# A change to a kernel

A Trainium2 kernel in Tile. Each change is traced through the code before it is run; then its result is given, and at the end why.

## The inputs

From the reference program:

~~~python
D_MODEL = 2048
BATCH = 1
SEQ = 256
DEPTH = 1
N_DIFF_HEADS = 8
DIFF_QK_DIM = 64
DIFF_V_DIM = 2 * DIFF_QK_DIM
N_DSA_HEADS = 8
DSA_HEAD_DIM = 128
N_IDX_HEADS = 16
IDX_DIM = 64
INDEX_TOPK = 256
D_FF = ((8 * D_MODEL // 3 + 255) // 256) * 256
ROPE_THETA = 500000.0
ROPE_FRACTION = 4
Q_BLOCK = 128
ADA_CHUNKS = 6
RMS_EPS = 1e-6
DIFF_Q = N_DIFF_HEADS * 2 * DIFF_QK_DIM
DIFF_K = N_DIFF_HEADS * 2 * DIFF_QK_DIM
DIFF_V = N_DIFF_HEADS * DIFF_V_DIM
DSA_Q = N_DSA_HEADS * DSA_HEAD_DIM
DSA_K = DSA_HEAD_DIM
DSA_V = DSA_HEAD_DIM
IDX_Q = N_IDX_HEADS * IDX_DIM
IDX_K = IDX_DIM
IDX_W = N_IDX_HEADS
PROJ_SIZES = (DIFF_Q, DIFF_K, DIFF_V, DSA_Q, DSA_K, DSA_V, IDX_Q, IDX_K, IDX_W)
PROJ_TOTAL = sum(PROJ_SIZES)
MIX_WIDTH = DIFF_V + N_DSA_HEADS * DSA_HEAD_DIM
N_HEADS = 16
QK_NOPE_DIM = 128
ROPE_DIM = 64
V_HEAD_DIM = 128
Q_LORA_RANK = 512
KV_LORA_RANK = 512
MLA_WIDTH = N_HEADS * V_HEAD_DIM
CONV_WIDTH = D_MODEL
CONV_K = 3
ROPE_THETA_2 = 10000.0
BLOCK_Q = 128
def setup_inputs(seed=0):
    out = dict(first_inputs(seed))
    for name, value in second_inputs(seed + 1).items():
        if name != "x":
            out[name + "_2"] = value
    return out
def setup_inputs(seed=0):
    import zlib
    import numpy as np
    out = dict(_drawn_inputs(seed))
    spreads = {}
    factors = {'lambda_q1': 8.0, 'q_a_norm_g_2': 8.0, 'kv_a_norm_g_2': 8.0, 'post_norm_g_2': 4.022}
    for name, (base, spread) in spreads.items():
        noise = np.random.default_rng([zlib.crc32(name.encode()), seed]).standard_normal(out[name].shape)
        drawn = base * np.exp(spread * noise) if base else spread * noise
        out[name] = __import__('jax').numpy.asarray(drawn.astype(out[name].dtype))
    for name, factor in factors.items():
        out[name] = (out[name] * factor).astype(out[name].dtype)
    return out
~~~

## The kernel

This version passes the check below. Parts that the changes do not touch are left out, as marked.

~~~python
import math
from collections import deque
from contextlib import ExitStack
import concourse.bass as bass
import concourse.tile as tile
from concourse import mybir
from concourse._compat import with_exitstack
F32 = mybir.dt.float32
R32 = mybir.dt.float32r
BF = mybir.dt.bfloat16
I32 = mybir.dt.int32
AF = mybir.ActivationFunctionType
OP = mybir.AluOpType
AX = mybir.AxisListType
P = 128
D = 2048
EPS = 1e-6
NEG = -1.0e30
TWO_PI = 2.0 * math.pi
MAGIC = 12582912.0
CW1 = 6.28125
CW2 = 0.0019350051879882812
CW3 = 3.0199159819e-07
PI_LO = 3.1415925
N_RAW = 4
N_SPLIT = 4
# ... lines 27 to 33 stand in the diff
class Handle:
    def __init__(self):
        self.done = False
@with_exitstack
def kernel_body(ctx: ExitStack, tc: tile.TileContext, a, freq, out):
    nc = tc.nc
    ctx.enter_context(nc.allow_low_precision("operands split exactly into two parts"))
    cst = ctx.enter_context(tc.tile_pool(name="cst", bufs=1))
    bigp = ctx.enter_context(tc.tile_pool(name="big", bufs=1))
    rawp = ctx.enter_context(tc.tile_pool(name="raw", bufs=N_RAW))
    whp = ctx.enter_context(tc.tile_pool(name="wh", bufs=N_SPLIT))
    wlp = ctx.enter_context(tc.tile_pool(name="wl", bufs=N_SPLIT))
    wk = ctx.enter_context(tc.tile_pool(name="wk", bufs=4))
# ... lines 47 to 51 left out
    V, A, G = nc.vector, nc.scalar, nc.gpsimd
# ... lines 53 to 66 left out
    slots = deque(range(14))
    slot_of = {}
    def big(name, shape=(P, 8, 256), dt=F32):
        i = slots.popleft()
        t = bigp.tile(list(shape), dt, name=name, tag=f"b{i}")
        slot_of[name] = i
        return t
    def free(*names):
        for n in names:
            slots.append(slot_of.pop(n))
    def wtile(shape=(P, 512), dt=F32, tag="w", bufs=4, name="w"):
        return wk.tile(list(shape), dt, name=name, tag=tag, bufs=bufs)
    def hold(name="hold"):
        return wtile(tag="hold", bufs=2, name=name)
# ... lines 81 to 92 left out
    def tp_bank():
        if state["ada_free"]:
            state["flip"] = (state["flip"] + 1) % 3
            if state["flip"] == 0:
                return psx.tile([P, 512], F32, name="tpb", tag="ada")
# ... lines 98 to 110 left out
    def spawn(gen, name=None):
        h = Handle()
        if name is not None:
            H[name] = h
        e = [gen, clock["t"], h]
        if step_gen(e):
            bg.append(e)
        return h
# ... lines 119 to 129 left out
    def require(names, where):
        t0 = clock["t"]
        while not all(x in H and H[x].done for x in names):
            assert bg, (names, where)
            tick(True)
        if clock["t"] > t0:
            LOG.append((round(clock["t"] - t0, 1), names, where))
    def flush():
        while bg:
            tick(True)
# ... lines 140 to 149 stand in the diff
            while k < len(self.kcs):
                item = {"kind": "w", "grp": self, "kcs": self.kcs[k:k + 4]}
                for j in range(k, min(k + 4, len(self.kcs)), 2):
# ... lines 153 to 165 stand in the diff
                u["last"] = i
                for t in ts:
                    last[t] = i
            return [{"kind": "mm", "unit": u, "ts": ts, "ends": [t for t in ts if last[t] == i],
                     "fin": u["last"] == i} for i, (u, ts) in enumerate(seq)]
    def run(steps):
        items, units, seen = [], [], set()
        for s in steps:
            if s["kind"] == "mm":
                u = s["unit"]
                if id(u) not in seen:
                    seen.add(id(u))
                    u["idx"] = len(units)
                    units.append(u)
                    if "pos" not in u["item"]:
                        u["item"]["pos"] = len(items)
                        u["item"]["left"] = 0
                        items.append(u["item"])
                    u["item"]["left"] += 1
            elif s["kind"] == "ada":
                s["item"]["pos"] = len(items)
                s["item"]["left"] = 1
                items.append(s["item"])
        pos = {"dma": 0, "split": 0}
        unit_done = [False] * len(units)
        first_open = 0
        def pump_dma():
            while pos["dma"] < len(items):
                i = pos["dma"]
                if i >= N_RAW and items[i - N_RAW]["left"]:
                    return
                it = items[i]
                it["tile"] = rawp.tile([P, 2048], F32, name="raw", tag="raw")
# ... lines 199 to 205 stand in the diff
                else:
                    it["load"](it["tile"])
                pos["dma"] += 1
        def pump_split(cur):
            while pos["split"] < len(units):
                i = pos["split"]
                if i > cur + LOOK or i - N_SPLIT >= first_open:
                    return
                u = units[i]
                if u["item"]["pos"] >= pos["dma"]:
                    return
                g = u["grp"]
                m = len(u["kcs"])
                src = u["item"]["view"][:, u["off"]:u["off"] + m, :]
                wh = whp.tile([P, 2, 512], R32, name="wh", tag="wh")
                wl = wlp.tile([P, 2, 512], R32, name="wl", tag="wl")
                u["wh"], u["wl"] = wh, wl
                A.activation(wh[:, :m, :g.n], src, AF.Copy)
                V.tensor_sub(wl[:, :m, :g.n], src, wh[:, :m, :g.n])
                u["item"]["left"] -= 1
# ... lines 226 to 232 stand in the diff
                continue
# ... lines 234 to 242 stand in the diff
            g = u["grp"]
            if g.need is not None:
                require([x for t in ts for x in g.need(u["kcs"], t)], g.name)
            while pos["split"] <= u["idx"]:
                n0 = pos["split"]
                pump_dma()
                pump_split(u["idx"])
                assert pos["split"] > n0, g.name
            for i, kc in enumerate(u["kcs"]):
                for t in ts:
                    if t not in g.ps:
                        g.ps[t] = mm_bank()
                    hi, lo = g.lhs(kc, t)
                    o = g.ps[t][:, :g.n]
                    fs, ls = kc == g.kcs[0], kc == g.kcs[-1]
                    mi = T.matmul(o, hi, u["wh"][:, i, :g.n], start=fs, stop=False)
                    if fs and t == 0:
                        MARK.append((g.name, mi.ins.name))
                    T.matmul(o, hi, u["wl"][:, i, :g.n], start=False, stop=False)
                    T.matmul(o, lo, u["wh"][:, i, :g.n], start=False, stop=ls)
                if i + 1 < len(u["kcs"]):
                    tick()
            if s["fin"]:
                unit_done[u["idx"]] = True
                while first_open < len(units) and unit_done[first_open]:
                    first_open += 1
            pump_split(u["idx"])
            for t in s["ends"]:
                spawn(g.post(t, g.ps[t][:, :g.n]), f"{g.name}.{t}")
            tick()
    def merge(xs, ys, frac=1.0):
        res, j = [], 0
        nx = max(1, int(frac * len([x for x in xs if x["kind"] == "mm"])))
        i = 0
        for x in xs:
            res.append(x)
            if x["kind"] == "mm":
                i += 1
                while j < len(ys) and (j + 1) * nx <= i * len(ys) + 0:
                    res.append(ys[j])
# ... lines 283 to 285 left out
    def call(fn):
        return {"kind": "call", "fn": fn}
# ... lines 288 to 295 left out
    v1 = wtile(tag="P", bufs=3, name="v1")
# ... lines 297 to 305 left out
    x_t = []
    for t in range(2):
        xt = big(f"x{t}", (P, D))
# ... lines 309 to 311 left out
        x_t.append(xt)
# ... lines 313 to 317 left out
    V.tensor_scalar(negi, ident, NEG, None, op0=OP.mult)
# ... lines 319 to 356 left out
    def tables():
        v2 = wtile(tag="P", bufs=3, name="v2")[:, :P]
# ... lines 359 to 367 left out
        V.tensor_scalar(gdiff, col2[:, 8:9], 0.8, None, op0=OP.mult)
        for i, nm in enumerate(("positions", "positions_2")):
            G.dma_start(pos[:, 2 * i:2 * i + 2], a[nm].rearrange("o (t p) -> p (o t)", p=P),
# ... lines 371 to 381 left out
        for t in range(2):
            V.tensor_scalar(ang_[:, t * NF:t * NF + 24], fr[:, 0:24], posf[:, t:t + 1], None, op0=OP.mult)
            V.tensor_scalar(ang_[:, t * NF + 24:(t + 1) * NF], fr[:, 24:NF], posf[:, 2 + t:3 + t], None,
                            op0=OP.mult)
        yield 4
        for nm, quarter in (("sin", 0.0), ("cos", 0.25)):
            V.tensor_scalar(kk, ang, 1.0 / TWO_PI, quarter, op0=OP.mult, op1=OP.add)
            V.tensor_scalar(kk, kk, MAGIC, None, op0=OP.add)
            V.tensor_scalar(kk, kk, MAGIC, None, op0=OP.subtract)
            V.scalar_tensor_tensor(red, kk, -CW1, ang, op0=OP.mult, op1=OP.add)
# ... lines 392 to 398 left out
        for rot, (o, h, f) in ROPE.items():
# ... lines 400 to 402 left out
            V.tensor_scalar(rsin[:, :, o:o + h], sv, -1.0, None, op0=OP.mult)
# ... lines 404 to 406 left out
        for i, nm in enumerate(("lambda_q1", "lambda_q2", "lambda_k1", "lambda_k2")):
            ap = a[nm]
# ... lines 409 to 416 left out
        V.tensor_scalar(nlam, nlam, 0.2, None, op0=OP.subtract)
    def rstd_of(ssq, n, width, name="rstd"):
        k = ssq.shape[1]
        v = small(k, name + "v")
        V.tensor_scalar(v, ssq, 1.0 / width, EPS, op0=OP.mult, op1=OP.add)
# ... lines 422 to 426 left out
        V.tensor_reduce(r, s4, axis=AX.X, op=OP.add)
# ... lines 428 to 440 left out
    def mk_pair(name):
        return ([big(f"{name}h0", dt=R32), big(f"{name}h1", dt=R32)],
                [big(f"{name}l0", dt=R32), big(f"{name}l1", dt=R32)])
    def free_pair(name):
        free(f"{name}h0", f"{name}h1", f"{name}l0", f"{name}l1")
    def put_quad(pair, q, t, src, scale=None):
# ... lines 447 to 450 left out
        if scale is None:
            A.activation(h, src, AF.Copy)
            V.tensor_sub(l, src, h)
        else:
            A.activation(h, src, AF.Copy, scale=scale)
            V.scalar_tensor_tensor(l, src, scale, h, op0=OP.mult, op1=OP.subtract)
    def ada_item(load, use, after=lambda: None):
        return {"kind": "ada", "item": {"kind": "ada", "load": load, "use": use}, "after": after}
# ... lines 459 to 461 left out
    hid = {}
# ... lines 463 to 466 left out
    def ada_chunk(ci):
        k0, nk = CH[ci]
        w = nk * P
        per = 1024 // w
        st = {}
        def mk(i):
            def load(tl):
                v = tl.rearrange("p (s c n) -> p s c n", s=2, n=w)
                for s in range(2):
                    nc.sync.dma_start(v[:, s], w_ada[i * per * P:(i + 1) * per * P,
                                                     s * D + k0 * P:s * D + k0 * P + w]
                                      .rearrange("(c p) n -> p c n", p=P))
            def use(tl):
                if i == 0:
                    st["ps"] = psx.tile([P, 512], F32, name="ada", tag="ada")
                v = tl.rearrange("p (s c n) -> p s c n", s=2, n=w)
                for c in range(per):
                    kc = i * per + c
                    for s in range(2):
                        r = 32 * (s + 2 * (c % 2))
                        T.matmul(st["ps"][r:r + 32, :w], crep[:, kc, :], v[:, s, c, :],
                                 start=kc < 2, stop=kc >= 14, tile_position=(0, r),
                                 skip_group_check=True)
            def after():
                if (i + 1) * per == 16:
                    spawn(ada_chunk_fin(ci, st["ps"]), f"h{ci}")
            return ada_item(load, use, after)
        return [mk(i) for i in range(16 // per)]
    def ada_chunk_fin(ci, ps):
        k0, nk = CH[ci]
        w = nk * P
        sb = wtile(name="adasb")
        A.activation(sb[:, :w], ps[:, :w], AF.Copy)
        yield 3.0
        pb = quad_transpose(sb[:, :w])
# ... lines 502 to 509 left out
        for kc in range(k0, k0 + nk, 2):
            tl, j = nT[kc // 8], kc % 8
            for d in range(2):
                V.tensor_scalar(tl[:, j + d, :], tl[:, j + d, :], Acol[:, kc + d:kc + d + 1],
                                tcol[:, kc + d:kc + d + 1], op0=OP.mult, op1=OP.add)
            h = hid["hi"][kc // 8][:, j:j + 2, :]
            A.activation(h, tl[:, j:j + 2, :], AF.Copy)
            V.tensor_sub(hid["lo"][kc // 8][:, j:j + 2, :], tl[:, j:j + 2, :], h)
            yield 0
        if ci == 4:
            free("nT0", "nT1")
    def ada_full(which, fin):
        st = {}
        def mk(kc):
            def load(tl):
                nc.sync.dma_start(tl, w_ada[kc * P:(kc + 1) * P, which * D:(which + 1) * D])
            def use(tl):
                if kc == 0:
                    st["ps"] = psx.tile([P, 512], F32, name="ada", tag="ada")
# ... lines 529 to 532 left out
            def after():
                if kc == 15:
                    spawn(fin(st["ps"]), f"ada{which}")
            return ada_item(load, use, after)
        return [mk(kc) for kc in range(16)]
    def col_fin(dst, boff, scale_g=None):
        def gen(ps):
            sb = wtile(name="adasb")
            A.activation(sb, ps, AF.Copy)
            yield 5.0
            pb = quad_transpose(sb)
            d = dst.rearrange("p (j b) -> p b j", b=4)
            V.tensor_copy(d, pb[:, :, 0:P:32])
            V.tensor_add(dst, dst, col1[:, boff:boff + 16])
            if scale_g is not None:
                V.scalar_tensor_tensor(dst, dst, 1.0, col1[:, scale_g:scale_g + 16], op0=OP.add,
                                       op1=OP.mult)
        return gen
    def row_fin(name, which, gname):
        def gen(ps):
            br, gr = hold("br"), wtile(name="gr")
            for j in range(4):
                for dst, ap, o in ((br, a["b_ada"], which * D), (gr, a[gname], 0)):
# ... lines 556 to 564 stand in the diff
            for j in range(4):
                pb = tp_bank()
                T.matmul(pb, ident[:, 32 * j:32 * j + 1].to_broadcast([P, P]), br, start=True, stop=True)
                A.activation(hid[name][:, 512 * j:512 * (j + 1)], pb, AF.Copy)
                yield
            if which == 5:
# ... lines 571 to 586 stand in the diff
            V.tensor_scalar(xs, xs, r, None, op0=OP.mult)
            pb = quad_transpose(xs)
            d = nT[q // 2][:, 4 * (q % 2):4 * (q % 2) + 4, t * P:(t + 1) * P]
            if q % 4 == 3:
# ... lines 591 to 597 stand in the diff
        for t in range(2):
            acc[nm, t] = big(f"acc{nm}{t}", (P, D))
    def acc_ap(c0, n, t):
        return acc["ABC"[c0 // D], t][:, c0 % D:c0 % D + n]
    w_in = a["w_in"][0]
    def post_acc(c0, n, first):
        def post(t, ps):
            d = acc_ap(c0, n, t)
            if first:
                A.activation(d, ps, AF.Copy)
            elif t == 0:
                V.tensor_add(d, ps, d)
            else:
                w = wtile(name="pa")
                A.activation(w[:, :n], ps, AF.Copy)
# ... lines 613 to 620 left out
    def chunk_of(kc):
        return [i for i, (k0, nk) in enumerate(CH) if k0 <= kc < k0 + nk][0]
    def win_groups(cols, kcs, first, tag):
        s = []
        for c0, n in cols:
            g = Grp(f"win{c0}_{tag}", w_in, c0, n, kcs, lhs1, post_acc(c0, n, first),
                    need=lambda ks, t: [f"h{chunk_of(k)}" for k in ks])
# ... lines 628 to 630 left out
    def idx_gen():
        iqT = big("iqT")
        misc = hid["misc"]
        for t in range(2):
            rope(acc["C", t][:, 256:1344].rearrange("p (n d) -> p n d", d=64)[:, :, 0:16], 16, t)
            V.tensor_scalar(iws[:, t, :], acc["C", t][:, 1344:1360], 1.0 / 32.0, None, op0=OP.mult)
# ... lines 637 to 642 left out
            A.activation(zk[0:64, 0, t * P:(t + 1) * P], pb[0:64, :P], AF.Copy)
            A.activation(zk[64:128, 1, t * P:(t + 1) * P], pb[64:128, :P], AF.Copy)
            yield 2.0
            for q in range(2):
                pb = quad_transpose(acc["C", t][:, 256 + 512 * q:768 + 512 * q])
                A.activation(iqT[:, 4 * q:4 * q + 4, t * P:(t + 1) * P], pb, AF.Copy)
                yield 2.0
        I = misc[:, 256:768].rearrange("p (t k) -> p t k", t=2)
        live = {}
# ... lines 652 to 661 left out
            r = wtile(tag="P", bufs=3, name="rel")
            A.activation(r[:, :2 * nk], live[it][:, :2 * nk], AF.Relu)
            live[it] = r
        def s2(it):
            t, p = it
            nk = P * (t + 1)
            r = live.pop(it)
            d = I[:, t, :nk]
            for j in range(2):
                w = iws[:, t, 2 * p + j:2 * p + j + 1]
                x = r[:, j * nk:(j + 1) * nk]
                if p == 0 and j == 0:
                    V.tensor_scalar(d, x, w, None, op0=OP.mult)
                else:
                    V.scalar_tensor_tensor(d, x, w, d, op0=OP.mult, op1=OP.add)
        yield from pipe([(t, p) for t in range(2) for p in range(8)], [s0, s1, s2], [0.0, 0.8, 1.6], 2.0)
        free("iqT")
        M = hid["M01"]
        for t in range(2):
            d = I[:, t, t * P:(t + 1) * P]
            V.scalar_tensor_tensor(d, caus, -3.0e38, d, op0=OP.mult, op1=OP.add)
# ... lines 683 to 693 left out
    def softmax_stage(b, nk, scale, name):
        b3 = b[:, :2 * nk].rearrange("p (j k) -> p j k", j=2)
        nm = small(2, "nm")
        V.tensor_reduce(nm, b3, axis=AX.X, op=OP.max, negate=True)
        V.tensor_scalar(nm, nm, scale, None, op0=OP.mult)
        pt = wtile(tag="P", bufs=3, name=name)
        p3 = pt[:, :2 * nk].rearrange("p (j k) -> p j k", j=2)
        sm = small(2, "sums")
        for j in range(2):
            A.activation(p3[:, j, :], b3[:, j, :], AF.Exp, bias=nm[:, j:j + 1], scale=scale,
                         accum_out=sm[:, j:j + 1])
        return p3, sm
    def dsa_prep():
        sqT = big("sqT")
        hid["sqT"] = sqT
        misc = hid["misc"]
        for t in range(2):
# ... lines 711 to 713 left out
            for q in range(2):
                pb = quad_transpose(acc["B", t][:, 1024 + 512 * q:1536 + 512 * q])
                A.activation(sqT[:, 4 * q:4 * q + 4, t * P:(t + 1) * P], pb, AF.Copy)
                yield 2.5
            pb = quad_transpose(acc["C", t][:, 0:P])
            A.activation(misc[:, t * P:(t + 1) * P], pb[:, 0, :], AF.Copy)
            yield 2.5
    def dsa_gen():
# ... lines 722 to 724 left out
        mh, ml = big("mh1", dt=R32), big("ml1", dt=R32)
        hid["mh1"], hid["ml1"] = mh, ml
        scale = P ** -0.5
        live = {}
# ... lines 729 to 742 left out
        def sC(it):
# ... lines 744 to 746 left out
            for j in range(2):
                V.tensor_scalar(p3[:, j, :], p3[:, j, :], r[:, j:j + 1], None, op0=OP.mult)
        def sD(it):
            t, p = it
            p3, _ = live.pop(it)
            pb = tp_bank()
            if p % 2 == 0:
                live["PT"] = [wtile(tag="PT", bufs=2, name="pt") for _ in range(t + 1)]
# ... lines 755 to 758 left out
            for kt in range(t + 1):
                A.activation(live["PT"][kt][:, (p % 2) * 256:(p % 2) * 256 + 256],
                             pb[:, 2 * kt * P:2 * (kt + 1) * P], AF.Copy)
        def sE(it):
# ... lines 763 to 771 left out
            A.activation(h, pb3, AF.Copy)
            V.tensor_sub(ml[:, 4 * q:4 * q + 4, t * P:(t + 1) * P], pb3, h)
        yield from pipe([(t, p) for t in range(2) for p in range(4)], [sA, sB, sC, sD, sE],
                        [0.0, 0.8, 3.4, 7.5, 10.6], 3.2)
        free("sqT", "misc", "accC0", "accC1")
    def diff_gen():
        while not done("dsa"):
            yield POLL
        kTz = [big("kTz0", (P, 4, 2, 256)), big("kTz1", (P, 4, 2, 256))]
        dqT = big("dqT")
# ... lines 782 to 788 left out
        for t in range(2):
            for q in range(2):
                pb = quad_transpose(acc["A", t][:, 1024 + 512 * q:1536 + 512 * q])
                A.activation(kTz[q][0:64, :, 0, t * P:(t + 1) * P], pb[0:64], AF.Copy)
# ... lines 793 to 795 left out
                A.activation(dqT[:, 4 * q:4 * q + 4, t * P:(t + 1) * P], pb, AF.Copy)
                yield 2.5
        free("accA0", "accA1")
# ... lines 799 to 802 left out
        mh, ml = big("mh0", dt=R32), big("ml0", dt=R32)
        hid["mh0"], hid["ml0"] = mh, ml
        scale = 64 ** -0.5
        live = {}
# ... lines 807 to 819 left out
        def sC(it):
# ... lines 821 to 824 left out
            V.tensor_scalar(p3[:, 0, :], p3[:, 0, :], r[:, 0:1], None, op0=OP.mult)
            V.scalar_tensor_tensor(p3[:, 0, :], p3[:, 1, :], r[:, 1:2], p3[:, 0, :], op0=OP.mult, op1=OP.add)
        def sD(it):
            t, h = it
            p3, _ = live.pop(it)
# ... lines 830 to 836 left out
            A.activation(pt[:, o:o + P * (t + 1)], pb[:, :P * (t + 1)], AF.Copy)
        def sE(it):
# ... lines 839 to 850 left out
            A.activation(o_sb, pb, AF.Copy)
            live["o"] = o_sb
        def sF(it):
# ... lines 854 to 858 left out
            A.activation(sq, o_sb, AF.Square)
# ... lines 860 to 862 left out
            for j in range(4):
                V.tensor_scalar(o_sb[:, j * P:(j + 1) * P], o_sb[:, j * P:(j + 1) * P], r[:, j:j + 1], None,
                                op0=OP.mult)
        def sG(it):
# ... lines 867 to 872 left out
            A.activation(hh, pb, AF.Copy, scale=gdiff)
            V.scalar_tensor_tensor(ml[:, 4 * q:4 * q + 4, t * P:(t + 1) * P], pb, gdiff, hh, op0=OP.mult,
                                   op1=OP.subtract)
        yield from pipe([(t, h) for t in range(2) for h in range(8)], [sA, sB, sC, sD, sE, sF, sG],
                        [0.0, 0.8, 3.4, 7.5, 10.6, 11.6, 16.0], 3.2)
        set_state("sc_free", True)
        free("kTz0", "kTz1", "dqT", "accB0", "accB1")
    def start_idx():
        require(["tables"], "idx")
        set_state("sc_free", False)
        hid["misc"] = big("misc", (P, D))
        hid["M01"] = wtile((P, 2, 256), BF, tag="hold", bufs=2, name="M01")
        spawn(idx_gen(), "idx")
    def start_dsa():
        spawn(dsa_prep(), "dsaprep")
        spawn(dsa_gen(), "dsa")
    def win_over():
        free_pair("h1")
# ... lines 891 to 897 stand in the diff
    steps += merge(win_groups(IDX_G + S_G, range(4, 8), False, "c2"), ada_chunk(3), 0.8)
    steps += merge(win_groups(IDX_G + S_G, range(8, 12), False, "c3"), ada_chunk(4), 0.8)
    steps += win_groups(IDX_G, range(12, 16), False, "c4") + [call(start_idx)]
    steps += win_groups(S_G, range(12, 16), False, "c4") + [call(start_dsa)]
    gate_a = ada_full(2, row_fin("Ga", 2, "g_attn_post"))
    shift_f = ada_full(3, col_fin(tfcol, 80))
    scale_f = ada_full(4, col_fin(Afcol, 96, 32))
    gate_f = ada_full(5, row_fin("Gf", 5, "g_ffn_post"))
    sd = win_groups(D_G, range(4, 16), False, "d")
    nd = [i for i, x in enumerate(sd) if x["unit"]["grp"].c0 == 2048][0]
    sd.insert(nd, call(start_diff))
# ... lines 909 to 916 left out
    def mo_alloc():
        win_over()
        hid["mo"] = True
        for t in range(2):
            mo[t] = big(f"mo{t}", (P, D))
    def x_reload():
        for t in range(2):
            xr[t] = big(f"xr{t}", (P, D))
            G.dma_start(xr[t], a["x"][0, t * P:(t + 1) * P, :])
    def post_o1(g):
        def post(t, ps):
            A.activation(mo[t][:, 512 * g:512 * (g + 1)], ps, AF.Copy)
            yield 0
        return post
    def post_norm_in(dst, ss, g, gain, fin):
        def post(t, ps):
            d = dst[t][:, 512 * g:512 * (g + 1)]
            V.tensor_add(d, ps, d)
            A.activation(wtile(name="junk"), d, AF.Square, accum_out=ss[:, t, g:g + 1])
# ... lines 936 to 940 left out
    def resid(t, q, r, src, x):
        xs = x[t][:, 512 * q:512 * (q + 1)]
        V.scalar_tensor_tensor(xs, src[t][:, 512 * q:512 * (q + 1)], r, xs, op0=OP.mult, op1=OP.add)
        return xs
    def put_split(pair, q, t, m3, eng):
        hi, lo = pair
        k = 4 * q
        h = hi[k // 8][:, k % 8:k % 8 + 4, t * P:(t + 1) * P]
        if eng is A:
            A.activation(h, m3, AF.Copy)
        else:
            V.tensor_copy(h, m3)
        V.tensor_sub(lo[k // 8][:, k % 8:k % 8 + 4, t * P:(t + 1) * P], m3, h)
    def fin_o(t):
        while not done("ada3", "ada4"):
            yield POLL
        if "h2" not in hid:
            hid["h2"] = mk_pair("h2")
        yield 0.5
        r = rstd_of(sum4(sso[:, t, :]), 1, D)
        s4 = small(4, "rn4")
        for q in range(4):
            xs = resid(t, q, r, mo, xr)
            A.activation(wtile(name="junk"), xs, AF.Square, accum_out=s4[:, q:q + 1])
        r2 = rstd_of(sum4(s4), 1, D)
        dg = wtile(name="dg")[:, :P]
        V.tensor_scalar(dg, ident, r2, None, op0=OP.mult)
        yield 4.5
        for q in range(4):
# ... lines 970 to 974 left out
            m3 = wtile(name="hm").rearrange("p (c q) -> p c q", q=P)
            for j in range(4):
                k = 4 * q + j
                A.activation(m3[:, j, :], pb[:, j * P:(j + 1) * P], AF.Identity, scale=Afcol[:, k:k + 1],
                             bias=tfcol[:, k:k + 1])
            put_split(hid["h2"], q, t, m3, V)
            mark(f"h2.{t}.{q}")
            yield 0.4
    so1, so2 = [], []
# ... lines 984 to 993 stand in the diff
        free("mh0", "ml0", "mh1", "ml1")
    DFF = 5632
    w_gate, w_up, w_down = a["w_gate"][0], a["w_up"][0], a["w_down"][0]
    lhs2 = lambda kc, t: hilo_lhs(*hid["h2"])(kc, t)
    sil = {}
    ffacc = [None, None]
    parts = [(0, 4), (4, 4), (8, 3)]
    def post_gate(g):
        def post(t, ps):
            sil[t] = hold("sil")
# ... lines 1004 to 1016 left out
    def ff_alloc():
        for t in range(2):
            ffacc[t] = big(f"ffacc{t}", (P, D))
    def post_down(g, p):
        def post(t, ps):
            d = ffacc[t][:, 512 * g:512 * (g + 1)]
            if p == 0:
                A.activation(d, ps, AF.Copy)
# ... lines 1025 to 1028 left out
    x2d = drp.tile([2 * P, D], F32, name="x2d")
# ... lines 1030 to 1032 left out
    def fin_f(t):
        if "h3" not in hid:
            free_pair("h2")
            hid["h3"] = mk_pair("h3")
        yield 0.5
        r = rstd_of(sum4(ssf[:, t, :]), 1, D)
        xs = [resid(t, q, r, ffacc, xr) for q in range(2)]
        yield 2.0
        for q in range(4):
            pb = quad_transpose(xs[q])
            m3 = wtile(name="hm").rearrange("p (c q) -> p c q", q=P)
# ... lines 1044 to 1054 stand in the diff
                         accum_out=s4[:, q:q + 1])
        G.tensor_copy(r3[:, t, 0:1], rstd_of(sum4(s4), 1, D))
        V.tensor_scalar(r3[:, t, 1:2], r3[:, t, 0:1], 0.5, None, op0=OP.mult)
        park(t)
        mark(f"r3.{t}")
    lhs_act = lambda p: (lambda kc, t: hilo_lhs(*hid["act"])(kc - 4 * parts[p][0], t))
    fsteps = []
    for p, (g0, ng) in enumerate(parts):
        if p == 0:
            fsteps.append(call(after_o))
# ... lines 1065 to 1073 stand in the diff
                ff_alloc()
            fsteps.append(call(rel_mo))
        for g in range(4):
            post = post_down(g, p) if p < 2 else post_norm_in(ffacc, ssf, g, "Gf", fin_f)
# ... lines 1078 to 1085 stand in the diff
    w_in2 = a["w_in_2"]
    lhs3 = lambda kc, t: hilo_lhs(*hid["h3"])(kc, t)
# ... lines 1088 to 1097 stand in the diff
        A.activation(wtile(name="junk"), x, AF.Square, accum_out=ss)
        r = rstd_of(ss, 1, 512)
        V.tensor_scalar(x, x, r, None, op0=OP.mult)
        yield
        pb = quad_transpose(x)
        m = wtile(name="lm")
        m3 = m.rearrange("p (c q) -> p c q", q=P)
        V.tensor_mul(m3, pb, col2[:, goff:goff + 4][:, :, None].to_broadcast([P, 4, P]))
        h = dst[:, 0:4, t * P:(t + 1) * P]
        A.activation(h, m3, AF.Copy)
# ... lines 1108 to 1113 stand in the diff
        yield from lora_norm(w, hid["qaT"], 0, t)
    def post_ck0(t, ps):
        cks[t] = hold("ck")
        A.activation(cks[t][:, 0:288], ps, AF.Copy, scale=r3[:, t, 0:1])
        yield 0
    def post_ck1(t, ps):
        A.activation(cks[t][:, 288:512], ps[:, 0:224], AF.Copy, scale=r3[:, t, 0:1])
        V.tensor_scalar(krope[:, t, :], ps[:, 224:288], r3[:, t, 0:1], None, op0=OP.mult)
        yield
        yield from lora_norm(cks[t], hid["ckT"], 4, t)
        yield
        rope(krope[:, t:t + 1, :], 64, t)
        kd = wtile(name="kd")
        V.tensor_copy(kd[:, :P].rearrange("p (r d) -> p r d", r=2),
                      krope[:, t:t + 1, :].to_broadcast([P, 2, 64]))
        yield
# ... lines 1130 to 1138 stand in the diff
    G_MLA, G_CONV, Z_MLA = 11328, 13376, 1088
    uT = {}
    mtok = {}
    def conv_alloc():
        hid["y"] = mk_pair("y")
    def post_cin(t, ps):
        sil[t] = hold("ci")
        A.activation(sil[t], ps, AF.Copy, scale=r3[:, t, 0:1])
        yield 0
    def post_cgate(g):
        def post(t, ps):
            w = wtile(name="u")
            V.scalar_tensor_tensor(w, ps, r3[:, t, 0:1], sil[t], op0=OP.mult, op1=OP.mult)
            yield
            if g not in uT:
                uT[g] = big(f"uT{g}", (P, 2, 4, 256))
            u = uT[g]
            A.activation(u[:, 0, :, t * P:(t + 1) * P], quad_transpose(w), AF.Copy)
            yield
            if t == 1:
                for j in range(4):
                    k = 4 * g + j
                    V.tensor_scalar(u[:, 1, j, :], u[:, 0, j, :], col2[:, 48 + k:49 + k], None, op0=OP.mult)
                    V.scalar_tensor_tensor(u[:, 1, j, 1:256], u[:, 0, j, 0:255], col2[:, 32 + k:33 + k],
                                           u[:, 1, j, 1:256], op0=OP.mult, op1=OP.add)
                    V.scalar_tensor_tensor(u[:, 1, j, 2:256], u[:, 0, j, 0:254], col2[:, 16 + k:17 + k],
                                           u[:, 1, j, 2:256], op0=OP.mult, op1=OP.add)
                    yield
        return post
    def post_zconv(t, ps):
        sil[t] = hold("zc")
        A.activation(sil[t], ps, AF.Silu, scale=r3[:, t, 0:1])
        yield 0
    def post_bgate(g):
        def post(t, ps):
            w = wtile(name="m")
            V.scalar_tensor_tensor(w, ps, r3[:, t, 0:1], sil[t], op0=OP.mult, op1=OP.mult)
# ... lines 1176 to 1184 left out
            if t == 1:
                free(f"uT{g}")
        return post
    csteps = [call(conv_alloc)]
    for g in range(4):
        for nm, c0, post in (("cin", C_IN, post_cin), ("cgate", C_GATE, post_cgate(g)),
                             ("zconv", Z_CONV, post_zconv), ("bgate", B_GATE, post_bgate(g))):
            csteps += Grp(f"{nm}{g}", w_in2, c0 + 512 * g, 512, range(16), lhs3, post).steps()
    steps += csteps
    yc = [None, None]
    def yc_alloc():
        for t in range(2):
            yc[t] = big(f"yc{t}", (P, D))
    def post_oconv(g):
        def post(t, ps):
            A.activation(yc[t][:, 512 * g:512 * (g + 1)], ps, AF.Copy)
# ... lines 1201 to 1203 left out
    steps.append(call(yc_alloc))
    for g in range(4):
        steps += Grp(f"oconv{g}", a["w_o_conv_2"], 512 * g, 512, range(16), lhs_y, post_oconv(g),
                     need=lambda ks, t: [f"bgate{k // 4}.{t}" for k in ks]).steps()
    knT, vt, qnT = [None, None], [None, None], [None, None]
    def kv_alloc():
        free_pair("y")
        for i in range(2):
            knT[i] = big(f"knT{i}")
            vt[i] = big(f"vt{i}", (P, D))
    def q_alloc():
        free("ckT")
        for i in range(2):
            qnT[i] = big(f"qnT{i}", (P, 16, P))
        hid["qrT"] = big("qrT")
    def lat_lhs(nm):
        return lambda kc, t: (hid[nm][:, kc, t * P:(t + 1) * P], hid[nm][:, 4 + kc, t * P:(t + 1) * P])
    def post_kv(g):
        def post(t, ps):
# ... lines 1223 to 1226 left out
            A.activation(vt[t][:, 256 * g:256 * (g + 1)].rearrange("p (h d) -> p h d", h=2),
                         p3[:, :, P:2 * P], AF.Copy)
# ... lines 1229 to 1231 left out
            A.activation(knT[h // 8][:, h % 8:h % 8 + 2, t * P:(t + 1) * P], pb, AF.Copy)
        return post
    def post_q(g):
        def post(t, ps):
# ... lines 1236 to 1238 left out
            A.activation(qw[:, :256].rearrange("p (h d) -> p h d", h=2), p3[:, :, 0:P], AF.Copy)
# ... lines 1240 to 1243 left out
            A.activation(qnT[t][:, 2 * g:2 * g + 2, :], pb[:, 0:2, :], AF.Copy)
        return post
    steps.append(call(kv_alloc))
    for g in range(8):
        steps += Grp(f"kvb{g}", a["w_kv_b_2"], 512 * g, 512, range(4), lat_lhs("ckT"), post_kv(g),
                     need=lambda ks, t: ["ck1.0", "ck1.1"]).steps()
    steps.append(call(q_alloc))
    for g in range(8):
        steps += Grp(f"qb{g}", a["w_q_b_2"], 384 * g, 384, range(4), lat_lhs("qaT"), post_q(g),
                     need=lambda ks, t: ["qa.0", "qa.1"]).steps()
    at = [None, None]
    def mla_gen():
        while not done(*[f"{n}{g}.{t}" for n in ("kvb", "qb") for g in range(8) for t in range(2)]):
            yield POLL
        free("qaT")
        scale = 1.0 / math.sqrt(192.0)
        live = {}
        qrT = hid["qrT"]
        def sA(it):
            t, p = it
            if p == 0:
                at[t] = big(f"at{t}", (P, D))
# ... lines 1266 to 1277 left out
        def sB(it):
# ... lines 1279 to 1284 left out
            if t == 0 and p == 7:
                free("qnT0")
        def sC(it):
            t, p = it
            p3 = live.pop(it)
# ... lines 1290 to 1296 left out
            A.activation(pt[:, :2 * (t + 1) * P], pb[:, :2 * (t + 1) * P], AF.Copy)
        def sD(it):
# ... lines 1299 to 1302 left out
            for pp in (p - 1, p):
                pt = live.pop(("PT", t, pp))
# ... lines 1305 to 1311 left out
            r = live.pop(("r", t, p // 2))
# ... lines 1313 to 1315 left out
        yield from pipe([(t, p) for t in range(2) for p in range(8)], [sA, sB, sC, sD],
                        [0.0, 0.8, 5.0, 8.0], 5.0)
        set_state("sc_free", True)
        free("qnT1", "qrT", "knT0", "knT1", "vt0", "vt1")
    def start_mla():
        set_state("sc_free", False)
        spawn(mla_gen(), "mla")
    def post_gconv(g):
        def post(t, ps):
# ... lines 1325 to 1327 left out
            V.scalar_tensor_tensor(y, th, 1.0, y, op0=OP.add, op1=OP.mult)
            yield 0
        return post
    def post_z(g):
        def post(t, ps):
            th = wtile(name="thz")
            A.activation(th, ps, AF.Tanh, scale=r3[:, t, 1:2])
            V.scalar_tensor_tensor(th, th, 1.0, ps, op0=OP.add, op1=OP.mult)
# ... lines 1336 to 1342 left out
            V.scalar_tensor_tensor(d, d, r3[:, t, 1:2], th, op0=OP.mult, op1=OP.mult)
# ... lines 1344 to 1346 left out
    steps.append(call(start_mla))
    for g in range(4):
        steps += Grp(f"gconv{g}", w_in2, G_CONV + 512 * g, 512, range(16), lhs3, post_gconv(g)).steps()
    for g in range(4):
        steps += Grp(f"zmla{g}", w_in2, Z_MLA + 512 * g, 512, range(16), lhs3, post_z(g),
                     need=(lambda ks, t: ["mla"]) if g else None).steps()
    thm = [None, None]
    def thm_alloc():
        for t in range(2):
            thm[t] = big(f"thm{t}", (P, D))
# ... lines 1357 to 1361 left out
    steps.append(call(thm_alloc))
    for g in range(4):
        steps += Grp(f"gmla{g}", w_in2, G_MLA + 512 * g, 512, range(16), lhs3, post_gmla(g)).steps()
    def mer_alloc():
        free_pair("h3")
        free("at0", "at1")
        hid["mer"] = mk_pair("mer")
    def post_omla(g):
        def post(t, ps):
            d = thm[t][:, 512 * g:512 * (g + 1)]
            V.scalar_tensor_tensor(d, d, 1.0, ps, op0=OP.add, op1=OP.mult)
# ... lines 1373 to 1377 left out
    steps.append(call(lambda: require([f"zmla{g}.{t}" for g in range(4) for t in range(2)], "mer")))
    steps.append(call(mer_alloc))
    for g in range(4):
        steps += Grp(f"omla{g}", a["w_o_mla_2"], 512 * g, 512, range(16), lhs_att, post_omla(g)).steps()
# ... lines 1382 to 1384 left out
    def out_alloc():
        free_pair("att")
        ap = a["post_norm_g_2"]
        hid["gp"] = big("gp", (P, D))
        G.dma_start(hid["gp"], bass.AP(tensor=ap.tensor, offset=ap.offset, ap=[[0, P], [1, D]]))
        for t in range(2):
            x2[t] = big(f"x2{t}", (P, D))
            G.dma_start(x2[t], x2d[t * P:(t + 1) * P, :])
    def ot_alloc():
        for t in range(2):
            ot[t] = big(f"ot{t}", (P, D))
    def post_out(g):
        def post(t, ps):
            s = slice(512 * g, 512 * (g + 1))
            A.activation(wtile(name="junk"), ps, AF.Square, accum_out=ssz[:, t, g:g + 1])
            V.tensor_mul(ot[t][:, s], ps, hid["gp"][:, s])
            yield 0
            if g == 3:
                r = rstd_of(sum4(ssz[:, t, :]), 1, D)
                for q in range(4):
                    s = slice(512 * q, 512 * (q + 1))
                    V.scalar_tensor_tensor(ot[t][:, s], ot[t][:, s], r, x2[t][:, s], op0=OP.mult, op1=OP.add)
                    nc.sync.dma_start(out[0, t * P:(t + 1) * P, s], ot[t][:, s])
        return post
    lhs_mer = lambda kc, t: hilo_lhs(*hid["mer"])(kc, t)
# ... lines 1410 to 1416 stand in the diff
        "w_in", "lambda_q1", "lambda_k1", "lambda_q2", "lambda_k2", "g_diff_sub", "w_o", "w_gate", "w_up",
        "w_down", "positions_2", "pre_norm_g_2", "w_in_2", "q_a_norm_g_2", "w_q_b_2", "kv_a_norm_g_2",
        "w_kv_b_2", "conv_w_2", "w_o_mla_2", "w_o_conv_2", "w_out_2", "post_norm_g_2"]
def kernel(**inputs):
    import numpy as _np
    import concourse.bacc as _bacc
    import concourse.tile as _tile
# ... lines 1424 to 1444 left out
~~~

## The check

Each version is built for the chip and then run in the instruction-level simulator with its race detector on. The run must end, and the outputs must be finite and agree with the reference within bounds. A version can fail by a data race, a semaphore race, a deadlock, NaN or inf, wrong values, a read of memory that it has not written, or a refusal by the build. The simulator fills memory that was never written with NaN and refuses most reads of bytes that still belong to an earlier tile. Tile gives a tile its slot at its first write; tiles of one tag take their slots in the order in which the code first writes them, while other ready work may be reordered; a deadlock over slots is found when the kernel is built. The race detector takes semaphore waits and drains, with what follows from them, as order. Queue order serves between TensorE's matmuls and transposes, except in the row-tile case below; on another engine it does not order a compute instruction's write after an earlier compute instruction's read, whatever the distance. It also counts as data races, when nothing orders them, two engines on one PSUM bank and 32-partition quadrant, reads included; two matmuls from different row tiles of one tiling mode into one bank and quadrant; and two Pool instructions in which different Q7 cores both read or both write the same 16 partitions, the cores being counted from each operand's start partition. A wait on an engine's compute instruction covers its earlier compute instructions. Most reads of SBUF or PSUM bytes last written under another tensor's name are refused, padding included.

## Change 1, to the kernel above

~~~diff
--- before.py
+++ after.py
@@ -27,7 +27,6 @@
 LOOK = 3
 WAIT = 3.2
 POLL = 1.0
-SPL = 2
 ACC_COLS = 5456
 LOG = []
 MARK = []
@@ -140,10 +139,10 @@
     def done(*names):
         return all(x in H and H[x].done for x in names)
     class Grp:
-        def __init__(self, name, w, c0, n, kcs, lhs, post, need=None, wk0=0, begin=0, end=0):
+        def __init__(self, name, w, c0, n, kcs, lhs, post, need=None, ts=(0, 1), end=1):
             self.name, self.w, self.c0, self.n, self.kcs = name, w, c0, n, list(kcs)
             self.lhs, self.post, self.need = lhs, post, need
-            self.wk0, self.begin, self.end = wk0, begin, end
+            self.ts, self.end = ts, end
             self.ps = {}
         def steps(self):
             units, k = [], 0
@@ -153,13 +152,11 @@
                     units.append({"grp": self, "item": item, "off": j - k, "kcs": self.kcs[j:j + 2]})
                 k += 4
             nu = len(units)
-            b = max(self.begin, 1)
-            e = max(b, nu - max(self.end, 1))
-            seq = []
-            if b:
-                seq += [(u, (0,)) for u in units[:b]] + [(u, (1,)) for u in units[:b]]
-            seq += [(u, (0, 1)) for u in units[b:e]]
-            if e < nu:
+            if len(self.ts) == 1:
+                seq = [(u, self.ts) for u in units]
+            else:
+                e = max(1, nu - self.end)
+                seq = [(units[0], (0,)), (units[0], (1,))] + [(u, (0, 1)) for u in units[1:e]]
                 seq += [(u, (0,)) for u in units[e:]] + [(u, (1,)) for u in units[e:]]
             last = {}
             for i, (u, ts) in enumerate(seq):
@@ -199,7 +196,7 @@
                 if it["kind"] == "w":
                     g = it["grp"]
                     kcs = it["kcs"]
-                    r0 = (kcs[0] - g.wk0) * P
+                    r0 = kcs[0] * P
                     src = g.w[r0:r0 + len(kcs) * P, g.c0:g.c0 + g.n].rearrange("(c p) n -> p c n", p=P)
                     it["view"] = it["tile"][:, :len(kcs) * g.n].rearrange("p (c n) -> p c n", n=g.n)
                     nc.sync.dma_start(it["view"], src)
@@ -226,7 +223,6 @@
                 pos["split"] += 1
                 pump_dma()
         pump_dma()
-        pump_split(0)
         for s in steps:
             if s["kind"] == "call":
                 s["fn"]()
@@ -234,9 +230,9 @@
             if s["kind"] == "ada":
                 s["item"]["use"](s["item"]["tile"])
                 s["item"]["left"] = 0
+                s["after"]()
                 pump_dma()
                 pump_split(max(0, first_open))
-                s["after"]()
                 tick()
                 continue
             u, ts = s["unit"], s["ts"]
@@ -556,9 +552,12 @@
                     G.dma_start(dst[32 * j:32 * j + 32, :],
                                 bass.AP(tensor=ap.tensor, offset=ap.offset + o + 512 * j,
                                         ap=[[0, 32], [1, 512]]))
-            V.tensor_add(br, ps, br)
+            sb = wtile(name="adasb")
+            A.activation(sb, ps, AF.Copy)
+            yield
+            V.tensor_add(br, sb, br)
             V.tensor_mul(br, br, gr)
-            yield
+            yield 5.0
             while "mo" not in hid:
                 yield POLL
             hid[name] = big(name, (P, D))
@@ -571,16 +570,21 @@
                 set_state("ada_free", True)
         return gen
     ssx = cst.tile([P, 2, 4], F32, name="ssx")
+    first = ada_chunk(0)
+    firsts = []
+    for i, it in enumerate(first):
+        firsts.append(big(f"ada{i}", (P, D)))
+        it["item"]["load"](firsts[i])
     for q in range(4):
-        for t in range(2):
-            xs = x_t[t][:, 512 * q:512 * (q + 1)]
-            if t == 0:
-                A.activation(wtile(name="junk"), xs, AF.Square, accum_out=ssx[:, t, q:q + 1])
-            else:
-                V.scalar_tensor_tensor(wtile(name="junk"), xs, 1.0, xs, op0=OP.mult, op1=OP.mult,
-                                       accum_out=ssx[:, t, q:q + 1])
+        xs = x_t[0][:, 512 * q:512 * (q + 1)]
+        A.activation(wtile(name="junk"), xs, AF.Square, accum_out=ssx[:, 0, q:q + 1])
     nT.extend([big("nT0"), big("nT1")])
     for t in range(2):
+        if t == 1:
+            for q in range(4):
+                xs = x_t[1][:, 512 * q:512 * (q + 1)]
+                V.scalar_tensor_tensor(wtile(name="junk"), xs, 1.0, xs, op0=OP.mult, op1=OP.mult,
+                                       accum_out=ssx[:, 1, q:q + 1])
         r = rstd_of(sum4(ssx[:, t, :]), 1, D)
         for q in range(4):
             xs = x_t[t][:, 512 * q:512 * (q + 1)]
@@ -591,7 +595,9 @@
                 V.tensor_copy(d, pb)
             else:
                 A.activation(d, pb, AF.Copy)
-    free("x0", "x1")
+        for i in (2 * t, 2 * t + 1):
+            first[i]["item"]["use"](firsts[i])
+    free("x0", "x1", "ada0", "ada1", "ada2", "ada3")
     hid["hi"], hid["lo"] = mk_pair("h1")
     acc = {}
     for nm in ("A", "B", "C"):
@@ -891,7 +897,8 @@
     def start_diff():
         spawn(diff_gen(), "diff")
     steps = []
-    steps += ada_chunk(0) + [call(lambda: spawn(tables(), "tables"))]
+    first[3]["after"]()
+    steps += [call(lambda: spawn(tables(), "tables"))]
     allc = IDX_G + S_G + D_G
     steps += merge(win_groups(allc, range(0, 2), True, "c0"), ada_chunk(1), 0.8)
     steps += merge(win_groups(allc, range(2, 4), False, "c1"), ada_chunk(2), 0.8)
@@ -984,10 +991,10 @@
     for g in range(4):
         so1 += Grp(f"wo1_{g}", w_o, 512 * g, 512, range(8, 16), mix_hi, post_o1(g),
                    need=lambda ks, t: ["dsa"]).steps()
-    for g in range(4):
+    for g, ts in ((0, (0, 1)), (1, (0, 1)), (2, (0, 1)), (3, (0,)), (3, (1,))):
         so2 += Grp(f"wo2_{g}", w_o, 512 * g, 512, range(0, 8), mix_hi,
                    post_norm_in(mo, sso, g, "Ga", fin_o),
-                   need=lambda ks, t: ["diff", "ada2"], end=SPL if g == 3 else 0).steps()
+                   need=lambda ks, t: ["diff", "ada2"], ts=ts).steps()
     steps += [call(mo_alloc)] + merge(so1, scale_f)
     steps += [call(x_reload)] + so2
     def after_o():
@@ -1044,11 +1051,12 @@
             for j in range(4):
                 k = 4 * q + j
                 A.activation(m3[:, j, :], pb[:, j, :], AF.Copy, scale=col1[:, 112 + k:113 + k])
-            put_split(hid["h3"], q, t, m3, V)
+            put_split(hid["h3"], q, t, m3, A)
             if q < 2:
                 xs.append(resid(t, q + 2, r, ffacc, xr))
             mark(f"h3.{t}.{q}")
-            yield 0.4
+            yield 0.8
+        yield 2.0
         s4 = small(4, "rn4")
         for q in range(4):
             A.activation(wtile(name="junk"), xr[t][:, 512 * q:512 * (q + 1)], AF.Square,
@@ -1065,9 +1073,9 @@
         fsteps.append(call(act_alloc))
         for g in range(g0, g0 + ng):
             for nm, w, post in (("gate", w_gate, post_gate(g)), ("up", w_up, post_up(g, g - g0))):
-                fsteps += Grp(f"{nm}{g}", w, 512 * g, 512, range(16), lhs2, post,
-                              need=lambda ks, t: [f"h2.{t}.{k // 4}" for k in ks],
-                              begin=SPL if nm + str(g) == "gate0" else 0).steps()
+                for ts in ((0,), (1,)) if nm + str(g) == "gate0" else ((0, 1),):
+                    fsteps += Grp(f"{nm}{g}", w, 512 * g, 512, range(16), lhs2, post,
+                                  need=lambda ks, t: [f"h2.{t}.{k // 4}" for k in ks], ts=ts).steps()
         if p == 0:
             def rel_mo():
                 free("mo0", "mo1", "Ga")
@@ -1078,8 +1086,9 @@
             def need(ks, t, p=p, g0=g0):
                 r = [f"up{k // 4}.{t}" for k in ks]
                 return r + (["ada5"] if p == 2 else [])
-            fsteps += Grp(f"down{p}_{g}", w_down, 512 * g, 512, range(4 * g0, 4 * (g0 + ng)), lhs_act(p),
-                          post, need=need, end=SPL if (p, g) == (2, 3) else 0).steps()
+            for ts in ((0,), (1,)) if (p, g) == (2, 3) else ((0, 1),):
+                fsteps += Grp(f"down{p}_{g}", w_down, 512 * g, 512, range(4 * g0, 4 * (g0 + ng)), lhs_act(p),
+                              post, need=need, ts=ts).steps()
     nf = len(fsteps) // 4
     steps += gate_f[:5] + merge(fsteps[:nf], gate_f[5:])
     steps += fsteps[nf:]
@@ -1088,10 +1097,11 @@
     need3 = lambda ks, t: [f"h3.{t}.{k // 4}" for k in ks]
     krope = cst.tile([P, 2, 64], F32, name="krope")
     cks = {}
+    def start2a():
+        free_pair("act")
+        hid["qaT"] = big("qaT", dt=R32)
     def start2():
         free("ffacc0", "ffacc1", "xr0", "xr1", "Gf")
-        free_pair("act")
-        hid["qaT"] = big("qaT", dt=R32)
         hid["ckT"] = big("ckT", dt=R32)
     def lora_norm(x, dst, goff, t):
         ss = small(1, "lss")
@@ -1108,6 +1118,8 @@
         V.tensor_sub(dst[:, 4:8, t * P:(t + 1) * P], m3, h)
     def post_qa(t, ps):
         require([f"r3.{t}"], "qa")
+        if "qaT" not in hid:
+            start2a()
         w = wtile(name="qa")
         A.activation(w, ps, AF.Copy, scale=r3[:, t, 0:1])
         yield
@@ -1130,9 +1142,9 @@
         pb = quad_transpose(kd[:, :P])
         A.activation(zk[0:64, 0, t * P:(t + 1) * P], pb[0:64, 0, :], AF.Copy)
         A.activation(zk[64:128, 1, t * P:(t + 1) * P], pb[64:128, 0, :], AF.Copy)
-    steps += Grp("qa", w_in2, 0, 512, range(16), lhs3, post_qa, need=need3, begin=SPL).steps()
+    for ts in ((0,), (1,)):
+        steps += Grp("qa", w_in2, 0, 512, range(16), lhs3, post_qa, need=need3, ts=ts).steps()
     steps.append(call(start2))
-    steps.insert(len(steps) - 1 - 8, steps.pop())
     steps += Grp("ck0", w_in2, 512, 288, range(16), lhs3, post_ck0).steps()
     steps += Grp("ck1", w_in2, 800, 288, range(16), lhs3, post_ck1).steps()
     C_IN, B_GATE, C_GATE, Z_CONV = 3136, 5184, 7232, 9280
@@ -1410,7 +1422,7 @@
     steps += [call(out_alloc), call(ot_alloc)]
     for g in range(4):
         steps += Grp(f"wout{g}", a["w_out_2"], 512 * g, 512, range(16), lhs_mer, post_out(g),
-                     need=lambda ks, t: [f"omla{k // 4}.{t}" for k in ks], end=SPL if g == 3 else 0).steps()
+                     need=lambda ks, t: [f"omla{k // 4}.{t}" for k in ks], end=2).steps()
     run(steps)
     flush()
 _INS = ["x", "c", "positions", "w_ada", "b_ada", "g_attn_pre", "g_attn_post", "g_ffn_pre", "g_ffn_post",
~~~

### Trace

1. Hunks in order.
 - `SPL` goes.
 - `Grp` drops `wk0` and `begin`, gains `ts`; `steps` builds a new `seq`.
 - `r0` becomes `kcs[0] * P`.
 - `pump_split(0)` goes; `s["after"]()` moves ahead of the pumps.
 - `row_fin` copies its `ada` bank to `adasb` (tag `w`, 4 slots) and yields twice.
 - Chunk 0 loads into big tiles `ada0..3` and multiplies inside the x loop; its `after` is called while `steps` is built.
 - `wo2_3`, `gate0`, `down2_3` and `qa` become two one-t groups each.
 - `fin_f` uses `put_split(..., A)` and longer yields.
 - `start2` splits: `start2a` frees `act` and makes `qaT` inside `post_qa`.
 - Every `wout` gets `end=2`.

2. Does the new `seq` cover each unit and t exactly once? For 16 kcs, nu=8 and end=1 give e=7: (u0,0),(u0,1), u1..u6 with both, (u7,0),(u7,1). That matches the old default. nu=1 gives e=1 and an empty tail, two entries. nu=2 (`kvb`) gives e=1, tail u1. With end=2, e=6: u6 and u7 for t0, then u6 and u7 for t1. A one-t group of 16 kcs is u0..u7, with `last[t]` at 7, so `ends` fires once and each `fin` is its own step. Start and stop come from `kc == g.kcs[0]` and `g.kcs[-1]`, per bank, so each accumulation group still opens with a clear, as the Trainium skill's PSUM page requires.

3. Can the window stall? In an end=2 tail u6 and u7 stay open together. `i - N_SPLIT >= first_open` with first_open=6 admits indices up to 9, so u7 (7-4=3) is split in time. One-t groups retire a unit per step. Without `pump_split(0)`, the first mm step enters `while pos["split"] <= u["idx"]`: `pump_dma` has loaded up to four items, item 0 is among them, and `pump_split(0)` advances. The assertion holds.

4. Do the duplicated groups collide? `gate0` twice carries one name, but handles are `gate0.0` and `gate0.1`, each spawned once. `g.ps` is per object, and weights are fetched again through their own items. The posts write `sil[t]`, `ffacc[t]`, `mo[t]`, indexed by t. `wk0` was 0 by default and no printed call passes another, so `r0` keeps its value.

5. Chunk 0. The three-way use of `first[2*t]`, `first[2*t+1]` with freed names `ada0..3` means four items, so per=4 and w=256. The view splits 2048 as 2*4*256, which fills the big tile exactly. Who writes it? `load` issues two sync DMAs, s=0 and s=1, covering both halves under the name `ada{i}` before `use`. Matmuls: i=0 opens with kc 0 and 1 at r = 0, 32, 64, 96, i=3 closes with kc 14 and 15. Only the column tile varies, `tile_position=(0, r)`, so there is no pair of row tiles. `crep` and `CH` are in omitted lines; `ada_chunk` is defined ahead of this call.

6. Slots at the start: x 0,1; ada 2..5; nT 6,7. Eight of 14. After `free(...)`, `h1` takes 8..11, `acc` takes 12,13,0,1,2,3; 4 and 5 remain. Total in use is 12, as before the change. Uses of x and ada are all emitted before the free, so the later acc writes wait on earlier-emitted readers only.

7. `first[3]["after"]()`: i=3, (3+1)*4 == 16, so `ada_chunk_fin(0, ps)` is spawned and `h0` registered. Its first step copies `ps`; `hid["hi"]` and `nT` already exist. The need `h0` of the c0 groups is met by ticking.

8. The x statistics: t=1's four reductions into `ssx[:, 1, q]` now come after t=0's, still before `sum4(ssx[:, 1, :])`. In each case all four columns are written first.

9. `row_fin`: could `gr` and `sb`, now both pinned over a yield, lock tag `w`? Their last readers, `V.tensor_add(br, sb, br)` and `V.tensor_mul(br, br, gr)`, need no new `w` tile. They need `br`, which may wait for a `hold` slot. For Gf: nf is about 346//4 = 86, and p=0's gate and up groups take 16+7*10=86 steps after two calls, so ada5 ends inside `up3`. `sil[0]` and `sil[1]` then hold both slots, and `br` waits for `post_up`'s read of `sil[0]`. If that post writes a `w` tile, two of the four slots are still free. Its body is omitted. No cycle appears on the printed lines. The add has two SBUF inputs at partition 0, so the Vector quadrant hazard is absent; the `ada` bank is released after the copy.

10. Big slots around Gf: h2 4, act 4, mo 2, xr 2, Ga 1 is 13, plus Gf is 14. `rel_mo` frees three before `ff_alloc` takes two. The limit is met exactly in either order, never passed. `yield 5.0` then polls `mo`, already set; p=2 downs require `ada5`.

11. Early `fin_o(0)`, during `wo2_3` for t1: mo 2, xr 2, Ga 1, mh/ml 4, h2 4 is 13. `gate0` t1 needs `h2.1.*`, so `fin_o(1)` has emitted its `mo` reads long before `rel_mo`.

12. Early `fin_f(0)`, during `down2_3` t1: it frees h2, whose readers (gate, up) are all emitted, and makes h3. `act` is still read by t1's matmuls; is it freed too soon? Only `start2a` frees it, from `post_qa(0)`, spawned after the whole `qa` t0 group, hence after every down matmul. Slots: h3 4, ffacc 2, xr 2, Gf 1, act 4 is 13, minus 4, plus qaT.

13. `start2` frees ffacc, xr and Gf. Has `fin_f` finished reading? `post_qa(t)` runs `require([f"r3.{t}"])` in its first step inside `spawn`, and `mark(f"r3.{t}")` is `fin_f`'s last line after `park(t)`. Both t are past that before the call. `ckT` is then written by ck1 only. `qaT` exists before `lora_norm` indexes it, because the test on `hid` precedes it.

14. `put_split` with A: `eng is A` takes the Activation copy from SBUF into the float32r tile, then the subtraction reads it. Scalar may read and write SBUF, and both instructions sit in one generator step. `post_qa(0)`'s `w` tile spans yields; `fin_f(1)`'s junk tiles are released after their one write, and slots come from a free pool.

15. Weighing: no printed line yields an unwritten read, an early free or a slot overrun. The riskiest new access is `qaT` taking a slot next to `act`, closed by its place after the `r3` require and after all down steps. Next is the extra `w` pin in `row_fin`, closed by two remaining slots. The forecast is a pass, with some doubt over omitted bodies and slot timing.

Verdict before the run: it passes the check (chance of passing: 82 in 100).

### Result

The version deadlocked.

~~~text
DeadlockException: Deadlock detected!
Tile br_5950 (needed by I-5952, InstDMACopy from kernel.py::552) is waiting for a slot of tag 'hold' of pool 'wk' (bufs=2); all of that tag's slots are held by sil_5810, sil_5818.
Tile raw_6001 (needed by I-6002, InstDMACopy from kernel.py::202) is waiting for a slot of tag 'raw' (without tag= or offset=, a tile's tag is its name) of pool 'raw' (bufs=4); all of that tag's slots are held by raw_5878, raw_5912, raw_5962, raw_5964.
If the tiles on a line above must be live at the same time, raise bufs= for their tag or give some of them another tag.
  line 1453, in kernel: with _tile.TileContext(nc) as tc:
~~~

## Trying a fix

The message says `br_5950` wants a `hold` slot, both kept by `sil_5810` and `sil_5818`; `raw_6001` lacks a `raw` slot, likely a consequence. Step 9 saw this wait and dismissed it. Two `gate0` groups give 16 steps where one gave 11, and `down2_3` 12 where it gave 9, so `len(fsteps)` rises from 339 to 347 and `nf` from 84 to 86. The old slice held all 81 gate and up steps plus `rel_mo`, so the last `ada5` item followed `up3`. The new slice holds 84 of 86: `row_fin` emits `br`, and work behind it, before `up3`'s unit 7 and the `post_up` that frees `sil`. A repair must put `ada5`'s end behind both posts again. Cutting at `rel_mo` does so without a third `hold` slot. `Ga` meets no `sil` pair.

~~~diff
--- before.py
+++ after.py
@@ -1090,5 +1090,5 @@
                 fsteps += Grp(f"down{p}_{g}", w_down, 512 * g, 512, range(4 * g0, 4 * (g0 + ng)), lhs_act(p),
                               post, need=need, ts=ts).steps()
-    nf = len(fsteps) // 4
+    nf = 1 + [i for i, x in enumerate(fsteps) if x["kind"] == "call"][2]
     steps += gate_f[:5] + merge(fsteps[:nf], gate_f[5:])
     steps += fsteps[nf:]
~~~

The third call in `fsteps` is `rel_mo`, at index 88, so `nf` is 89 with 86 matmul steps. The eleventh merged item follows the 86th, after both `up3` posts are spawned, as in the passing version. Big slots stay within 14, and `br` is read long before `gate4` needs `hold`. Doubt remains over the left-out body of `post_up`, the added `adasb` pin, and a later fault in the conv or `fin_f` part that this deadlock hid. Chance of passing: 74 in 100.

The patched version passed the check.

The run confirms that moving the merge's end behind `up3` removes the deadlock; the patched version was not run on a chip. It is a cure: both posts are spawned before `br` asks for its slot. The lines in which `post_up` reads `sil` are left out, so that the reads come before the request rests on the runs and not on printed lines. It gives up starting `row_fin` inside `up3`. "A repair must put `ada5`'s end behind both posts" is too strong, since storage for `br` outside `hold` would also avoid that wait. "`Ga` meets no `sil` pair" rests partly on left-out lines.

## Why change 1 failed

The rule, which the build's message states, is that a tile waits while all slots of its tag are held. Here the code emitted the reads that release those slots after the new request. How that wait comes back to the holders is not named. Likely `gr`'s first write stays behind `br`'s, and later `w` tiles stay behind `gr`.

Before the change the slice ended exactly at `rel_mo`, so the last `gate_f` item came after both posts of `up3` had been spawned. Nothing in the code tied the two together: the quotient `len(fsteps) // 4` happened to fall there.

On a chip. The build stops while the instructions are being ordered, so no program exists and nothing reaches a chip.

The trace in hindsight. Step 9 went wrong. It found the wait of `br` on `post_up`'s read, then closed with "No cycle appears on the printed lines" because two `w` slots were free. It assumed that a free count suffices. First writes within a tag follow code order, and `gr`'s first `G.dma_start` comes right after `br`'s, ahead of `sb` and of any later `w` tile. That write, likely held behind `br`'s, probably stood in front of the work that had to release `sil`.

Recounting the old slice as well would have shown the new danger; the trace counted where `ada5` ends only in the new version. Its "about 346" is 347, and the quotient 86 stands. The printed lines do not settle the exact pull that ties `br` to `post_up`, so step 9 should have stayed open. Step 15 repeated the error with "closed by two remaining slots".

A small slip in step 10 changed nothing: "The limit is met exactly in either order" holds only when Gf comes before `rel_mo`, since after it Gf makes 13.

To carry over. When a change alters step counts that feed a `merge`, recount where each interleaved item lands in both versions, and check whether it asks for a tile of a tag whose slots are all held by tiles that only later-emitted code releases. Free slots in a second tag do not close that question when its next first write comes after the blocked one.
